# A change to a kernel

A Trainium2 kernel in raw Bass. Each change is traced through the code before it is run; then its result is given, and at the end why.

## The inputs

From the reference program:

~~~python
D_MODEL = 1024
BATCH = 1
SEQ = 512
DEPTH = 2
DEC_BATCH = 8
DEC_SEQ = 16
PAST_LEN = 256
CHUNK = 64
Q_BLOCK = 128
EPS = 1e-6
GLA_HEADS = 4
GLA_DK = 64
GLA_DV = 128
GLA_GATE_RANK = 16
GLA_GATE_NORM = 16.0
MLA_HEADS = 8
MLA_Q_LORA = 384
MLA_KV_LORA = 256
MLA_NOPE = 64
MLA_ROPE = 32
MLA_V = 64
MLA_SCALE = 1.0 / math.sqrt(MLA_NOPE + MLA_ROPE)
ROPE_BASE = 10000.0
MIX_WIDTH = GLA_HEADS * GLA_DV + MLA_HEADS * MLA_V
D_FF = 2816
N_MOD = 9
SPLITS = (GLA_HEADS * GLA_DK, GLA_HEADS * GLA_DK, GLA_HEADS * GLA_DV, GLA_GATE_RANK,
          GLA_HEADS * GLA_DV, MLA_Q_LORA, MLA_KV_LORA, MLA_ROPE)
IN_COLS = GLA_HEADS * (2 * GLA_DK + 2 * GLA_DV) + GLA_GATE_RANK + MLA_Q_LORA + MLA_KV_LORA + MLA_ROPE
kernel_name = 'hymba_gla_mla_macaron_stream'
_drawn_inputs = setup_inputs
def setup_inputs(seed: int = 0) -> dict:
    key = jax.random.key(seed)
    ks = jax.random.split(key, 24)
    def nrm(k, shape, scale=1.0):
        return jax.random.normal(k, shape, jnp.float32) * scale
    return {
        'x_prompt': nrm(ks[0], (BATCH, SEQ, D_MODEL)),
        'x_sample': nrm(ks[1], (DEC_BATCH, DEC_SEQ, D_MODEL)),
        'cache_ckv': nrm(ks[2], (DEPTH, DEC_BATCH, PAST_LEN, MLA_KV_LORA)),
        'cache_kpe': nrm(ks[3], (DEPTH, DEC_BATCH, PAST_LEN, MLA_ROPE)),
        'state_gla': nrm(ks[4], (DEPTH, DEC_BATCH, GLA_HEADS, GLA_DK, GLA_DV), 0.5),
        'c_prompt': nrm(ks[5], (BATCH, D_MODEL)),
        'c_sample': nrm(ks[6], (DEC_BATCH, D_MODEL)),
        'ln_g': 1.0 + nrm(ks[7], (DEPTH, 3, D_MODEL), 0.02),
        'w_ada': nrm(ks[8], (DEPTH, D_MODEL, N_MOD * D_MODEL), 0.3 * D_MODEL ** -0.5),
        'b_ada': nrm(ks[9], (DEPTH, N_MOD * D_MODEL), 0.01),
        'w_ffn1_in': nrm(ks[10], (DEPTH, D_MODEL, 2 * D_FF), D_MODEL ** -0.5),
        'w_ffn1_out': nrm(ks[11], (DEPTH, D_FF, D_MODEL), D_FF ** -0.5),
        'w_ffn2_in': nrm(ks[12], (DEPTH, D_MODEL, 2 * D_FF), D_MODEL ** -0.5),
        'w_ffn2_out': nrm(ks[13], (DEPTH, D_FF, D_MODEL), D_FF ** -0.5),
        'w_in': nrm(ks[14], (DEPTH, D_MODEL, IN_COLS), D_MODEL ** -0.5),
        'w_gk2': nrm(ks[15], (DEPTH, GLA_GATE_RANK, GLA_HEADS * GLA_DK), GLA_GATE_RANK ** -0.5),
        'b_gk2': nrm(ks[16], (DEPTH, GLA_HEADS * GLA_DK), 0.01),
        'gla_norm_g': 1.0 + nrm(ks[17], (DEPTH, GLA_DV), 0.02),
        'mla_qnorm_g': 1.0 + nrm(ks[18], (DEPTH, MLA_Q_LORA), 0.02),
        'w_uq': nrm(ks[19], (DEPTH, MLA_Q_LORA, MLA_HEADS * (MLA_NOPE + MLA_ROPE)), MLA_Q_LORA ** -0.5),
        'mla_kvnorm_g': 1.0 + nrm(ks[20], (DEPTH, MLA_KV_LORA), 0.02),
        'w_ukv': nrm(ks[21], (DEPTH, MLA_KV_LORA, MLA_HEADS * (MLA_NOPE + MLA_V)), MLA_KV_LORA ** -0.5),
        'w_out': nrm(ks[22], (DEPTH, MIX_WIDTH, D_MODEL), MIX_WIDTH ** -0.5),
        'final_g': 1.0 + nrm(ks[23], (D_MODEL,), 0.02),
    }
def setup_inputs(seed=0):
    import zlib
    import numpy as np
    out = dict(_drawn_inputs(seed))
    spreads = {}
    factors = {'b_gk2': 8.0,
     'gla_norm_g': 4.926,
     'mla_qnorm_g': 8.0,
     'mla_kvnorm_g': 2.942,
     'final_g': 2.895}
    for name, (base, spread) in spreads.items():
        noise = np.random.default_rng([zlib.crc32(name.encode()), seed]).standard_normal(out[name].shape)
        drawn = base * np.exp(spread * noise) if base else spread * noise
        out[name] = jnp.asarray(drawn.astype(out[name].dtype))
    for name, factor in factors.items():
        out[name] = (out[name] * factor).astype(out[name].dtype)
    return out
~~~

## The kernel

This version passes the check below. Parts that the changes do not touch are left out, as marked.

~~~python
from contextlib import ExitStack
import concourse.bass as bass
from concourse import mybir
F32 = mybir.dt.float32
F32R = mybir.dt.float32r
ALU = mybir.AluOpType
ACT = mybir.ActivationFunctionType
AX = mybir.AxisListType
P = 128
D = 1024
DC = D // P
SEQ, NDEC, DSEQ, PAST = 512, 8, 16, 256
NT = SEQ + NDEC * DSEQ
HALF = NT // 2
HP1 = SEQ - HALF
NS = 1 + NDEC
DEPTH = 2
NFF = 22
PORT = (8, 8, 6)
PBASE = (0, 8, 16)
FFN_U = 2 * NFF + 3 * DC
MIX_U = 32
MIX_T = DC
OUT_T = 6 * DC + MIX_T
LAYER_U = 2 * FFN_U + MIX_U
TOTAL_U = DEPTH * LAYER_U
LEAD = 4
UW = 8 * P
DV_STEPS = 101
ADA_PRO = 7
ADA_IN = 11
NMOD = 72
EPS = 1e-6
CH, SUB = 64, 16
NCH, NSUB = SEQ // CH, CH // SUB
GH, GK, GV, GR = 4, 64, 128, 16
MH, NOPE, ROPE, MV = 8, 64, 32, 64
QL, KL = 3, 2
MLA_SCALE = (NOPE + ROPE) ** -0.5
GATE_NORM = 16.0
KHAT = [NCH * SUB * i * (i + 1) // 2 for i in range(NSUB + 1)]
SHARP = -1e30
T4 = NT * 4
NPB = 5
U_S, U_GQ, U_GK, U_GOG, U_GV, U_CQ, U_CKV, U_UQ, U_UK, U_UV, U_OUT = 0, 1, 3, 5, 9, 13, 16, 18, 22, 23, 24
class Signal:
    def __init__(self, sem, per_layer):
        self.sem, self.per_layer, self.sent = sem, per_layer, 0
    def send(self, ins):
        ins.then_inc(self.sem, 1)
        self.sent += 1
    def wait(self, eng, l, k):
        assert 0 <= k < self.per_layer
        eng.wait_ge(self.sem, l * self.per_layer + (k + 1))
    def last(self, eng, l):
        self.wait(eng, l, self.sent - 1)
def build(nc, xT, cT, lng, bada, fing, selc, wmain, wada, scanm, gk2_in, gains_in, tri_in, bd_in, seqm_in,
          ident_in, mrow_in, cs_in, ukT, wuv_in, past_kT, past_v, past_pe, s0_in,
          y_out, ckv_out, kpe_out, glap_out, glas_out):
    with ExitStack() as ctx:
        where = [16512]
        def sb(name, shape, dt=F32, at=None):
            n = 4
            for d in shape[1:]:
                n *= d
            if at is None:
                at = where[0]
                where[0] += (n + 31) // 32 * 32
            return nc.alloc_sbuf_tensor_at(name, shape, dt, offset=at), at + (n + 31) // 32 * 32
        def new(name, shape, dt=F32):
            return sb(name, shape, dt)[0]
        def sem(name):
            return ctx.enter_context(nc.semaphore(name))
        bank = [ctx.enter_context(nc.psum_tensor(f"bank{i}", [P, 512], F32)) for i in range(8)]
        ADA_ACC, ADA_SEL = bank[6], bank[7]
        ADA_FIRST = (bank[6], bank[5])
# ... lines 77 to 135 left out
        def in_a(name, shape, at, dt=F32):
            return sb(name, shape, dt, at=arena_a + at)[0]
        def in_b(name, shape, at, dt=F32):
            return sb(name, shape, dt, at=arena_b + at)[0]
        def in_n(name, shape, half, tiles, dt=F32):
            return sb(name, shape, dt, at=n_at + half * DC * T4 + tiles * T4)[0]
# ... lines 142 to 232 left out
        def signal(name, per_layer):
            signals.append(Signal(sem(name), per_layer))
            return signals[-1]
# ... lines 236 to 305 left out
        def unit(l, f, p, k):
            at = 0 if f == 0 else FFN_U + MIX_U
            at += sum(2 * PORT[q] + DC for q in range(p))
            return l * LAYER_U + at + k
        def half_pair(l, f, p, c, s):
            return (l * 2 + f) * 2 * NFF + 2 * (PBASE[p] + c) + s
        def pair(l, f, p, c):
            return (l * 2 + f) * NFF + PBASE[p] + c
        OSPAN = ((0, 512), (512, 1024), (1024, 1280))
        GLA_BANKS = (dict(A=4, AS=5, KT=0, KTS=(7, 0), DS=(1, 2), DSS=(3, 6), O=(4, 5, 7), ST=(1, 2, 3)),
                     dict(A=0, AS=6, KT=1, KTS=(4, 0), DS=(2, 3), DSS=(1, 4), O=(5, 7, 0), ST=(2, 3, 6)))
        QBANKS = ((1, 4), (2, 3), (6, 5), (7, 0)) * 2
        SBANKS, TBANKS = (6, 5, 2, 3), (7, 0)
        def out_tile(l, f, p, m):
            return l * OUT_T + f * (3 * DC + MIX_T) + p * DC + m
        cols = (slice(0, HALF), slice(HALF, NT))
        @block.sync
        def _(sp):
            def load_main(at, s):
                sp.dma_start(raw[s][:], wmain[at]).then_inc(raw_full[s], 16)
            def load_next(at, s):
                sp.wait_ge(wlo_done, at - 1)
                load_main(at, s)
            def load_ada(at, s, ring):
                if ring:
                    sp.wait_ge(alo_done, at + 5 - ring)
                sp.dma_start(araw[s][:], wada[at]).then_inc(ada_full[s], 16)
            sp.dma_start(c_in[:], cT).then_inc(const_in, 16)
            sp.dma_start(b_ada[:], bada).then_inc(const_in, 16)
            sp.dma_start(ln_g[:], lng).then_inc(const_in, 16)
            sp.dma_start(fin_g[:], fing).then_inc(const_in, 16)
            sp.dma_start(sel[:], selc).then_inc(const_in, 16)
            for k in range(8):
                load_ada(k, k, 0)
            sp.dma_start(x[:], xT).then_inc(x_in, 16)
            load_main(0, 0)
            load_main(1, 1)
            for dst, src in ((gains, gains_in), (tri, tri_in), (bd, bd_in),
                             (seqm, seqm_in), (ident, ident_in), (mrow, mrow_in)):
                sp.dma_start(dst[:], src).then_inc(cst_in, 16)
            with sp.Fori(1, ADA_PRO) as i:
                for k in range(8):
                    load_ada(8 * i + k, k, 8)
            for k in (2, 3):
                load_next(k, k % 2)
            with sp.Fori(0, DEPTH) as l:
                for f in range(2):
                    for p in range(3):
                        with sp.Fori(0, PORT[p] // 2) as i:
                            for k in range(4):
                                if f == 0:
                                    load_ada(DEPTH * ADA_PRO * 4 + l * ADA_IN * 4 + (PBASE[p] * 2 + 4 * i) + k, k % 2, 2)
                                load_next(unit(l, f, p, 0) + 4 * i + k + LEAD, k % 2)
                        with sp.Fori(0, DC // 2) as i:
                            for k in range(2):
                                load_next(unit(l, f, p, 2 * PORT[p]) + 2 * i + k + LEAD, k)
                    if f == 0:
                        with sp.Fori(0, MIX_U // 2) as i:
                            for k in range(2):
                                load_next(l * LAYER_U + FFN_U + 2 * i + k + LEAD, k)
            sp.wait_ge(y_done, 2 * DC)
            sp.dma_start(y_out, y_sb[:]).then_inc(y_stored, 16)
            sp.wait_ge(y_stored, 16)
            sp.wait_ge(kv_st, 32 * DEPTH)
            sp.wait_ge(gla_st, 64 * DEPTH)
        @block.gpsimd
        def _(pool):
            def low(at, slot):
                pool.wait_ge(whi_done, at + 1)
                pool.tensor_tensor(w_lo[slot][:], raw[slot % 2][:].rearrange("p (c m) -> p c m", m=P),
                                   w_hi[slot][:].bitcast(F32), ALU.subtract).then_inc(wlo_done, 1)
            def norm_samples(g, wait_x):
                sv = us[:].rearrange("p m (i t) -> p m i t", t=DSEQ)
                wait_x()
                pool.wait_ge(mab_done, 2 * g + 2)
                pool.tensor_tensor(sv, x[:, :, SEQ:NT].rearrange("p m (i t) -> p m i t", t=DSEQ),
                                   mod_a[:, :, 1:NS].unsqueeze(3).broadcast_to((P, DC, NDEC, DSEQ)),
                                   ALU.mult).then_inc(us_step, 1)
                pool.wait_ge(rstd_done, 2 * g + 2)
                pool.wait_ge(us_step, 3 * g + 1)
                pool.tensor_tensor(us[:], us[:], rstd[:, SEQ:NT].unsqueeze(1).broadcast_to((P, DC, P)),
                                   ALU.mult).then_inc(us_step, 1)
                pool.wait_ge(us_step, 3 * g + 2)
                pool.tensor_tensor(sv, sv, mod_b[:, :, 1:NS].unsqueeze(3).broadcast_to((P, DC, NDEC, DSEQ)),
                                   ALU.add).then_inc(us_step, 1)
            for k in range(LEAD):
                low(k, k)
            with pool.Fori(0, DEPTH) as l:
                for n, (first, count) in enumerate(((0, FFN_U), (FFN_U, MIX_U), (FFN_U + MIX_U, FFN_U))):
                    def wait_x():
                        if n == 0:
                            pool.wait_ge(x_in, 16)
                        pool.wait_ge(x_done, l * OUT_T + (0, 3 * DC, 3 * DC + MIX_T)[n] + 1)
                    norm_samples(3 * l + n, wait_x)
                    with pool.Fori(0, count // 4) as i:
                        for k in range(4):
                            low(l * LAYER_U + first + 4 * i + k + LEAD, (k + LEAD) % 4)
        @block.scalar
        def _(act):
            def split_hi(at, at2, slot):
                act.wait_ge(raw_full[slot % 2], 16 * (at2 + 1))
                act.wait_ge(wslot_free, at + 1)
                act.copy(w_hi[slot][:], raw[slot % 2][:].rearrange("p (c m) -> p c m", m=P)).then_inc(whi_done, 1)
            def ada_hi(at, nth, s, ring):
                act.wait_ge(ada_full[s], 16 * (nth + 1))
                act.wait_ge(aslot_free, at + 5 - ring)
                act.copy(a_hi[s % 4][:], araw[s][:].rearrange("p (c m) -> p c m", m=512)).then_inc(ahi_done, 1)
            def square(g, m, wait_x):
                wait_x()
                if m >= 3:
                    act.wait_ge(acc_done, 8 * g + m - 2)
                dst = acc if m == 0 else sq[m % 2]
                act.activation(dst[:], x[:, m, :], ACT.Square).then_inc(sq_done, 1)
            def last_squares(g, at):
                act.wait_ge(acc_done, 8 * g + DC - 3)
                for s in range(2):
                    if at is None:
                        act.wait_ge(x_in, 16)
                    elif s == 0:
                        act.wait_ge(y_free, 2 * at + 5)
                    else:
                        act.wait_ge(x_done, at + 2)
                    act.activation(sq[(DC - 1) % 2][:, cols[s]], x[:, DC - 1, cols[s]], ACT.Square).then_inc(sq_done, 1)
            def norm_rstd(g):
                act.wait_ge(warm_done, g + 1)
                act.activation(warm[:], eps[:], ACT.Sqrt).then_inc(warm_done, 1)
                for s in range(2):
                    act.wait_ge(stat_done, 2 * g + s + 1)
                    act.activation(rms[:, cols[s]], bank[4 + s][:, 0:HALF], ACT.Sqrt,
                                   bias=eps[:, 0:1], scale=1.0 / D).then_inc(rms_done, 1)
            def norm_hi(g):
                for k in range(2 * DC):
                    m, c = k % DC, slice(0, HALF) if k < DC else slice(HALF, SEQ)
                    act.wait_ge(u_done, 2 * DC * g + k + 1)
                    act.activation(n_hi[:, m, c], u[k % 3][:, 0:c.stop - c.start], ACT.Identity,
                                   bias=mod_b[:, m, 0:1]).then_inc(nhi_done, 1)
                    if k == DC:
                        act.wait_ge(us_step, 3 * g + 3)
                        act.copy(n_hi[:, :, SEQ:NT], us[:]).then_inc(nhi_s_done, 1)
            def ffn(l, f):
                for p in range(3):
                    with act.Fori(0, PORT[p] // 2) as i:
                        for q in range(2):
                            if f == 0:
                                for k in range(2):
                                    a = 4 * i + 2 * q + k + l * ADA_IN * 4 + PBASE[p] * 2 + DEPTH * ADA_PRO * 4
                                    a2 = 2 * i + q + l * ADA_IN * 2 + PBASE[p] + ADA_PRO
                                    ada_hi(a, a2, k, 2)
                            for s in range(2):
                                hp = half_pair(l, f, p, 2 * i + q, s)
                                if s == 0:
                                    act.wait_ge(gate_done, pair(l, f, p, 2 * i + q) + 1)
                                else:
                                    act.wait_ge(wslot_free, unit(l, f, p, 0) + 4 * i + 2 * q + 6)
                                act.wait_ge(gate_free, hp + 1)
                                act.activation(sil[s][:], bank[2 * s][:, 0:HALF], ACT.Silu).then_inc(sil_done, 1)
                            for k in range(2):
                                split_hi(unit(l, f, p, 0) + 4 * i + 2 * q + k + LEAD,
                                         l * (LAYER_U // 2) + (unit(0, f, p, 0) + LEAD) // 2 + 2 * i + q, 2 * q + k)
                    for m in range(DC):
                        if p == 2:
                            if m >= 1:
                                square(3 * l + 2 * f + 1, m - 1,
                                       lambda: act.wait_ge(x_done, out_tile(l, f, p, m - 1) + 2))
                            if m == DC - 1:
                                last_squares(3 * l + 2 * f + 1, out_tile(l, f, 2, m))
                        k = 2 * PORT[p] + m
                        split_hi(unit(l, f, p, k) + LEAD, l * (LAYER_U // 2) + (unit(0, f, p, k) + LEAD) // 2, k % 4)
            def mix_act(l):
                def feed(k):
                    split_hi(l * LAYER_U + FFN_U + k + LEAD, l * (LAYER_U // 2) + (FFN_U + k + LEAD) // 2, k % 4)
                def tile_done(s, n, k):
                    if s == 0:
                        proj_mm.wait(act, l, n)
                    else:
                        act.wait_ge(wslot_free, l * LAYER_U + FFN_U + k + 5)
                def exp_decay(dst, src):
                    e_done.send(act.activation(dst, src, ACT.Exp, scale=1.0 / GATE_NORM))
                def query_exps(j):
                    scan_done.wait(act, l, j)
                    if j:
                        qk_ready.wait(act, l, 0)
                    exp_decay(e_b[:], gb[:, j, :])
                    dec.wait(act, l, 3 * j)
                    exp_decay(k_dec[:], k_dec[:])
                def key_exps(j):
                    dec.wait(act, l, 3 * j + 1)
                    exp_decay(k_sub[:], k_sub[:])
                    dec.wait(act, l, 3 * j + 2)
                    exp_decay(k_dec[:], k_dec[:])
                act.wait_ge(n_ready, 2 * DC * (3 * l + 1) + 2 * DC)
                act.wait_ge(ns_ready, 3 * l + 2)
                act.dma_start(scan_m[:], scanm).then_inc(scan_in, 16)
                act.dma_start(w_gk[:], gk2_in[bass.ds(l, 1)].rearrange("l r c -> (l r) c")).then_inc(scan_in, 16)
                act.dma_start(s_s[:], s0_in[bass.ds(2 * l, 1)].rearrange("l p i v -> (l p) i v")).then_inc(s_in, 16)
                bank_of = {U_GQ: (2, 3), U_GQ + 1: (6, 7), U_GK: (4, 5), U_GK + 1: (0, 1)}
                for k in range(U_GQ, U_GOG):
                    if k >= 2:
                        feed(k - 2)
                    dst, j = (gq, k - U_GQ) if k < U_GK else (gk, k - U_GK)
                    for s in range(2):
# ... lines 507 to 509 left out
                for h in range(GH):
                    feed(U_GOG + h - 2)
                    for s in range(2):
                        tile_done(s, 5 + h, U_GOG + h)
                        b = ((2, 3), (6, 7), (4, 5), (0, 1))[h][s]
                        gog_out.send(act.activation(gog[:, h, cols[s]], bank[b][:, 0:HALF], ACT.Silu))
                feed(7)
                feed(8)
                zabs.wait(act, l, 0)
                soft_e.send(act.activation(soft[:], soft[:], ACT.Exp))
                soft_e.last(act, l)
                soft_e.send(act.activation(soft[:], soft[:], ACT.Ln, bias=ones[:, 0:1]))
                feed(9)
                feed(10)
                query_exps(0)
                feed(11)
                for c in range(QL):
                    if c:
                        feed(U_CQ + c - 2)
                    for s in range(2):
                        tile_done(s, 9 + c, U_CQ + c)
                        b = ((3, 6), (7, 4), (5, 0))[c][s]
                        cq_out.send(act.copy(cq[:, c, cols[s]], bank[b][:, 0:HALF]))
                feed(U_CKV - 2)
                key_exps(0)
                feed(U_CKV - 1)
                act.wait_ge(wslot_free, l * LAYER_U + FFN_U + U_CKV + 1 + 5)
                for c in range(QL + KL):
# ... lines 538 to 552 left out
                for i in range(4):
                    b = bank[(1, 2, 3, 6)[i]][:, 0:HALF]
                    lrs.wait(act, l, i)
                    lrs.send(act.activation(b, b, ACT.Exp, scale=-0.5))
                feed(16)
                feed(17)
                for c in range(QL):
                    lat_n.wait(act, l, 2 * c + 1)
# ... lines 561 to 609 left out
                for h in range(MH):
                    if h % 2 == 0:
                        if h < 4:
                            feed(U_UQ + h // 2)
                    for s in range(2):
                        if h % 2 and s:
                            act.wait_ge(wslot_free, l * LAYER_U + FFN_U + U_UQ + h // 2 + 5)
                        else:
                            q_mm.wait(act, l, 3 * (h // 2) + 2 * (h % 2) + s)
                        if h == 0 and s == 0:
                            o_mm.wait(act, l, 5)
                        qh_out.send(act.mul(q_h[0:NOPE, h, cols[s]], bank[QBANKS[h][s]][0:NOPE, 0:HALF], MLA_SCALE))
                feed(20)
                for hp in range(4):
                    if hp < 3:
# ... lines 625 to 629 left out
                    kh_out.send(act.copy(k_h[0:NOPE, 2 * hp + 1, :], b[NOPE:P, :]))
                feed(21)
                feed(22)
                feed(23)
                kpe_done.wait(act, l, 1)
                act.dma_start(kpe_out[bass.ds(l, 1)].rearrange("l r n -> (l r) n"), kg[NOPE:96, :]).then_inc(kv_st, 16)
# ... lines 636 to 640 left out
                def load_keys(i):
                    n = i % NPB
                    if i >= NPB:
                        s_mm.wait(act, l, i - NPB)
                    at = l * NDEC + i
                    for dst, src in ((pk_t[n][:], past_kT[bass.ds(at, 1)].rearrange("a p c n -> (a p) c n")),
                                     (pp_t[n][NOPE:96, :], past_pe[bass.ds(at, 1)].rearrange("a p n -> (a p) n"))):
                        act.dma_start(dst, src).then_inc(keys_in[n], 16)
                def load_values(i):
                    n = i % NPB
                    if i >= NPB:
                        ol_mm.wait(act, l, i - NPB)
                    act.dma_start(pv[n][:], past_v[bass.ds(l * NDEC + i, 1)].rearrange("a p c n -> (a p) c n"))\
                        .then_inc(vals_in[n], 16)
# ... lines 655 to 668 left out
                for it in range(40 + 6):
# ... lines 670 to 694 left out
                        t_mm.wait(act, l, jt)
                        if jt < NDEC:
                            if jt >= 2:
                                ol_mm.wait(act, l, jt - 2)
                            pt_out.send(act.copy(pt_s[jt % 2][:], b[:, 0:3 * P].rearrange("p (c t) -> p c t", t=P)))
                        else:
                            qt = (jt - NDEC) % 4
                            if jt >= NDEC + 3:
                                pv_mm.wait(act, l, jt - NDEC - 3)
                            pt_out.send(act.copy(pt_p[jt % 3][:, 0:qt + 1, :],
                                                 b[:, 0:P * (qt + 1)].rearrange("p (c t) -> p c t", t=P)))
                    if NPB <= it + 4 < NDEC:
                        load_keys(it + 4)
                    if NPB <= it + 1 < NDEC:
                        load_values(it + 1)
                    if it == NDEC + 7:
                        uv_mm.wait(act, l, 0)
                        ohi_out.send(act.copy(o_hi[:, 4:8, SEQ:NT], bank[1][:, :].rearrange("p (c t) -> p c t", t=P)))
                    hp = (it - 5 - NDEC - 7) // 8
                    if it == NDEC + 8 * hp + 12 and 0 <= hp < 4:
                        pv_mm.wait(act, l, 8 * hp + 7)
                        ohi_out.send(act.copy(o_hi[:, 4 + hp, 0:SEQ], bank[(4, 1)[hp % 2]][:, :]))
                for m in range(DC):
                    if m >= 1:
                        square(3 * l + 2, m - 1, lambda: act.wait_ge(x_done, l * OUT_T + 3 * DC + m - 1 + 2))
                    if m < 6:
                        feed(24 + m)
                last_squares(3 * l + 2, l * OUT_T + 3 * DC + DC - 1)
                for k in (30, 31):
                    feed(k)
            act.sem_inc(warm_done, 1)
            act.wait_ge(const_done, 1)
            act.wait_ge(const_in, 80)
            act.activation(c_sil[:], c_in[:], ACT.Silu).then_inc(csil_done, 1)
            for k in range(8):
                ada_hi(k, 0, k, 4)
            for m in range(DC - 1):
                square(0, m, lambda: act.wait_ge(x_in, 16))
            last_squares(0, None)
            with act.Fori(1, ADA_PRO) as i:
                for k in range(8):
                    ada_hi(8 * i + k, i, k, 4)
            for k in range(LEAD):
                split_hi(k, k // 2, k)
            with act.Fori(0, DEPTH) as l:
                norm_rstd(3 * l)
                norm_hi(3 * l)
                ffn(l, 0)
                norm_rstd(3 * l + 1)
                norm_hi(3 * l + 1)
                mix_act(l)
                norm_rstd(3 * l + 2)
                norm_hi(3 * l + 2)
                ffn(l, 1)
            norm_rstd(3 * DEPTH)
        @block.tensor
        def _(pe):
            pe.sem_inc(wslot_free, 4)
            pe.sem_inc(aslot_free, 4)
            def mm3(out, w, c, r_hi, r_lo, first, last):
                pe.matmul(out, w_hi[w][:, c, :], r_hi, start=first, stop=False)
                pe.matmul(out, w_hi[w][:, c, :], r_lo, start=False, stop=False)
                return pe.matmul(out, w_lo[w][:, c, :], r_hi, start=False, stop=last)
            def ada_unit(at, k, s, dst=ADA_ACC):
                pe.wait_ge(alo_done, at + 5)
                for c in range(2):
                    for w in (a_hi, a_lo):
                        mm = pe.matmul(dst[:, :], c_st[:, 2 * k + c, :], w[s][:, c, :],
                                       start=(k == 0 and c == 0 and w is a_hi),
                                       stop=(k == 3 and c == 1 and w is a_lo))
                mm.then_inc(aslot_free, 1)
            def ada_first(t):
                pe.wait_ge(ev_done, t + 1)
            def ada_select(t):
                pe.wait_ge(ev_done, t + 2)
                for j in range(4):
                    mm = pe.matmul(ADA_SEL[:, j * NS:(j + 1) * NS], ev[:, j * P:(j + 1) * P], sel[:],
                                   start=True, stop=True)
                mm.then_inc(sel_done, 1)
            def stats(g):
                for s in range(2):
                    pe.wait_ge(acc_done, 8 * g + 7 + s)
                    pe.matmul(bank[4 + s][:, 0:HALF], ones[:], acc[:, cols[s]], start=True, stop=True)\
                        .then_inc(stat_done, 1)
            def tokens_in(g, s, c):
                if s == 1 and c == 0:
                    pe.wait_ge(ns_ready, g + 1)
                pe.wait_ge(n_ready, 2 * DC * g + s * DC + c + 1)
            def ffn(l, f):
                g = 3 * l + 2 * f
                for p in range(3):
                    def body(i, g=None):
                        for q in range(2):
                            t = DEPTH * ADA_PRO + l * ADA_IN + PBASE[p] // 2 + i
                            for s in range(2):
                                pe.wait_ge(gate_free, half_pair(l, f, p, 2 * i + q, s) + 1)
                                if q == 0 and s == 1:
                                    pe.wait_ge(y_free, 4 + 2 * out_tile(l, f, p, 0))
                                order = [(w, c) for w in range(2) for c in range(DC)]
                                if g is not None and q == 0:
                                    order.sort(key=lambda wc: wc[1])
                                for w, c in order:
                                    if s == 0 and c == 0:
                                        pe.wait_ge(wlo_done, unit(l, f, p, 0) + 4 * i + 2 * q + w + 1)
                                    if g is not None and q == 0 and w == 0:
                                        tokens_in(g, s, c)
                                    mm = mm3(bank[2 * s + w][:, 0:HALF], 2 * q + w, c, n_hi[:, c, cols[s]],
                                             n_lo[:, c, cols[s]], c == 0, c == DC - 1)
                                    if c == DC - 1 and s == 1:
                                        mm.then_inc(wslot_free, 1)
                                    elif c == DC - 1 and w == 1:
                                        mm.then_inc(gate_done, 1)
                                if s == 1 - q and f == 0:
                                    if q == 0:
                                        ada_first(t)
                                    for k in range(2):
                                        ada_unit(4 * t + 2 * q + k, 2 * q + k, k)
                            if f == 0 and q == 1:
                                ada_select(t)
                    if p == 0:
                        body(0, g)
                    with pe.Fori(int(p == 0), PORT[p] // 2) as i:
                        body(i)
                    for m in range(DC):
                        slot = (2 * PORT[p] + m) % 4
                        pe.wait_ge(wlo_done, unit(l, f, p, 2 * PORT[p] + m) + 1)
                        for s in range(2):
                            pe.wait_ge(y_free, 2 * out_tile(l, f, p, m) + s + 1)
                            dst = bank[4 + s] if m % 2 == 0 else bank[2 + s]
                            for c in range(PORT[p]):
                                if m == 0 and c in (0, PORT[p] - 1):
                                    cc = PORT[p] - 2 if c == 0 else PORT[p] - 1
                                    pe.wait_ge(h_ready, half_pair(l, f, p, cc, s) + 3)
                                mm = mm3(dst[:, 0:HALF], slot, c, h_hi[:, c, cols[s]], h_lo[:, c, cols[s]],
                                         c == 0, c == PORT[p] - 1)
                            mm.then_inc(wslot_free if s else out_done, 1)
            def mix_pe(l):
                def unit_in(k):
                    pe.wait_ge(wlo_done, l * LAYER_U + FFN_U + k + 1)
                def tile(k, n, chunks, first, r_hi, r_lo, banks, waits, s0):
                    slot = k % 4
                    for s in range(2):
                        for sg, w in waits[s]:
                            sg.wait(pe, l, w)
                        for c in range(chunks):
                            mm = mm3(bank[banks[s]][:, 0:HALF], slot, first + c, r_hi[:, c, cols[s]], r_lo[:, c, cols[s]],
                                     c == 0, c == chunks - 1)
                        if s == 1 and first + chunks == n:
                            mm.then_inc(wslot_free, 1)
                        else:
                            s0.send(mm)
                def proj(k, banks, waits):
                    unit_in(k)
                    tile(k, DC, DC, 0, n_hi, n_lo, banks, waits, proj_mm)
# ... lines 849 to 872 left out
                for q in range(4):
                    unit_in(U_GV + q)
                    slot = (U_GV + q) % 4
                    for t in range(5):
# ... lines 877 to 881 left out
                        for c in range(2):
                            wh = w_hi[slot][:, 4 * c:4 * c + 4, :]
                            wl = w_lo[slot][:, 4 * c:4 * c + 4, :]
                            pe.matmul(out[:, :], n_hi[:, 2 * q + c, tok], wh, start=(q == 0 and c == 0), stop=False)
                            pe.matmul(out[:, :], n_hi[:, 2 * q + c, tok], wl, start=False, stop=False)
                            mm = pe.matmul(out[:, :], n_lo[:, 2 * q + c, tok], wh, start=False,
                                           stop=(q == 3 and c == 1))
                        if t == 4:
                            mm.then_inc(wslot_free, 1)
# ... lines 891 to 999 left out
                def gla_stats(j):
                    b = GLA_BANKS[j]
                    for i, (c0, c1) in enumerate(OSPAN):
                        osq.wait(pe, l, 3 * j + i)
                        if j == 0:
                            ds_out.wait(pe, l, (0, 1, 2)[i])
                        else:
                            ds_out.wait(pe, l, (4, 5, 5)[i])
                            att_out.wait(pe, l, 3)
                            kds_out.wait(pe, l, 1)
                        ost_mm.send(pe.matmul(bank[b["ST"][i]][:, 0:c1 - c0], ones[:], o_sq[:, c0:c1],
                                              start=True, stop=True))
# ... lines 1012 to 1111 left out
                def transposes(it):
                    b = bank[TBANKS[it % 2]]
                    p_norm.wait(pe, l, it)
                    if it >= 2:
                        pt_out.wait(pe, l, it - 2)
                    else:
                        vm_out.wait(pe, l, 2 + it)
                    src, n = (p_s[it % 4], 3) if it < NDEC else (p_p[it % 4], (it - NDEC) % 4 + 1)
                    for c in range(n):
                        mm = pe.transpose(b[:, c * P:(c + 1) * P], src[:, c * P:(c + 1) * P], ident[:])
                    t_mm.send(mm)
                def values(it):
# ... lines 1124 to 1141 left out
                    hp, r0 = h // 2, MV * (h % 2)
                    if h % 2 == 0 and qt == 0:
                        sg, w = ((ol_out, 7), (olo, 4), (olo, 5), (olo, 6))[hp]
                        sg.wait(pe, l, w)
# ... lines 1146 to 1182 left out
            def ada_pair(i):
                for n in range(DEPTH):
                    t = DEPTH * i + n
                    for k in range(4):
                        ada_unit(4 * t + k, k, k, ADA_FIRST[n])
                        if k == 1 and not (n == 0 and isinstance(i, int)):
                            ada_select(t - 1)
            ada_pair(0)
            with pe.Fori(1, ADA_PRO) as i:
                ada_pair(i)
            ada_select(DEPTH * ADA_PRO - 1)
            pe.wait_ge(cst_in, 16 * 6)
            stats(0)
# ... lines 1196 to 1203 left out
        def _(dve):
# ... lines 1205 to 1210 left out
            def ada_lo(at, s):
                dve.wait_ge(ahi_done, at + 1)
                dve.tensor_tensor(a_lo[s % 4][:], araw[s][:].rearrange("p (c m) -> p c m", m=512),
                                  a_hi[s % 4][:].bitcast(F32), ALU.subtract).then_inc(alo_done, 1)
            def ada_evict(t, src=ADA_ACC):
                dve.wait_ge(aslot_free, 4 * t + 8)
                dve.tensor_copy(ev[:], src[0:2 * NS, :]).then_inc(ev_done, 1)
            def ada_bias(t, l, f4):
                dve.wait_ge(sel_done, t + 1)
                dve.tensor_tensor(mods[:, l, f4, :], ADA_SEL[:, 0:4 * NS].rearrange("p (j n) -> p j n", n=NS),
                                  b_ada[:, l, f4].unsqueeze(2).broadcast_to((P, 4, NS)), ALU.add)\
                    .then_inc(mod_done, 1)
            def root(g, s):
                dve.wait_ge(rms_done, 2 * g + s + 1)
                dve.reciprocal(rstd[:, cols[s]], rms[:, cols[s]]).then_inc(rstd_done, 1)
            def mod_ab(l, k, ready):
                dve.wait_ge(mod_done, ready)
                dve.scalar_tensor_tensor(out=mod_a[:], in0=mods[:, l, 24 * k + 8:24 * k + 16, :], scalar=1.0,
                                         in1=ln_g[:, l, k, :].unsqueeze(2).broadcast_to((P, DC, NS)),
                                         op0=ALU.add, op1=ALU.mult).then_inc(mab_done, 1)
                dve.tensor_copy(mod_b[:], mods[:, l, 24 * k:24 * k + 8, :]).then_inc(mab_done, 1)
# ... lines 1232 to 1238 left out
                def span(k):
                    return slice(0, HALF) if k < DC else slice(HALF, SEQ)
                def lo(k):
                    c = span(k)
                    dve.wait_ge(nhi_done, 2 * DC * g + k + 1)
                    dve.scalar_tensor_tensor(out=n_lo[:, k % DC, c], in0=u[k % 3][:, 0:c.stop - c.start],
                                             scalar=mod_b[:, k % DC, 0:1], in1=n_hi[:, k % DC, c].bitcast(F32),
                                             op0=ALU.add, op1=ALU.subtract).then_inc(n_ready, 1)
# ... lines 1247 to 1280 left out
            def add_square(g, m):
                dve.wait_ge(sq_done, 9 * g + m + 1)
                if m > 1:
                    dve.wait_ge(acc_done, 8 * g + m - 1)
                dve.tensor_tensor(acc[:], acc[:], sq[m % 2][:], ALU.add).then_inc(acc_done, 1)
            def add_last_square(g, s):
                dve.wait_ge(sq_done, 9 * g + DC + s)
                dve.wait_ge(acc_done, 8 * g + DC - 2 + s)
                dve.tensor_tensor(acc[:, cols[s]], acc[:, cols[s]], sq[(DC - 1) % 2][:, cols[s]], ALU.add)\
                    .then_inc(acc_done, 1)
            def ffn(l, f):
                for p in range(3):
                    with dve.Fori(0, PORT[p] // 2) as i:
                        t = DEPTH * ADA_PRO + l * ADA_IN + PBASE[p] // 2 + i
                        for q in range(2):
                            if f == 0:
                                for k in range(2):
                                    ada_lo(4 * t + 2 * q + k, k)
                            for s in range(2):
                                if f == 0 and q == 1 and s == 1:
                                    ada_evict(t)
                                hp = half_pair(l, f, p, 2 * i + q, s)
                                dve.wait_ge(sil_done, hp + 1)
                                dve.wait_ge(h_ready, hp + 1)
                                dve.tensor_tensor(hf[s][:], sil[s][:], bank[2 * s + 1][:, 0:HALF], ALU.mult)\
                                    .then_inc(gate_free, 1)
                                dve.wait_ge(gate_free, hp + 3)
                                hid = bass.ds(2 * i + q, 1)
                                dve.tensor_copy(h_hi[:, hid, cols[s]], hf[s][:].unsqueeze(1)).then_inc(hhi_done, 1)
                                dve.wait_ge(hhi_done, hp + 1)
                                dve.tensor_tensor(h_lo[:, hid, cols[s]], hf[s][:].unsqueeze(1),
                                                  h_hi[:, hid, cols[s]].bitcast(F32), ALU.subtract)\
                                    .then_inc(h_ready, 1)
                        if f == 0:
                            ada_bias(t, l, bass.ds(4 * ADA_PRO + 4 * (PBASE[p] // 2) + 4 * i, 4))
                    if p == 0:
                        dve.wait_ge(modg_done, 3 * l + 2 * f + 1)
                    if p == 2 and f == 0:
                        mod_ab(l, 1, DEPTH * ADA_PRO + ADA_IN + l * ADA_IN)
                    for m in range(DC):
                        y = bank[4:6] if m % 2 == 0 else bank[2:4]
                        g = 3 * l + 2 * f + 1
                        residual(out_tile(l, f, p, m), m, *y, unit(l, f, p, 2 * PORT[p] + m),
                                 (lambda: add_square(g, DC - 2), lambda: add_last_square(g, 0))
                                 if p == 2 and m == DC - 1 else ())
                        if p == 2 and 2 <= m < DC - 1:
                            add_square(g, m - 1)
                add_last_square(g, 1)
            def mix_dve(l):
                def own(ins):
                    dv.send(ins)
                    dv.last(dve, l)
                def used(k):
                    dve.wait_ge(wslot_free, l * LAYER_U + FFN_U + k + 5)
# ... lines 1335 to 1501 left out
                def gla_finish(j):
                    b = GLA_BANKS[j]
                    for i, (c0, c1) in enumerate(OSPAN):
                        orn.wait(dve, l, 6 * j + 3 + i)
                        o_mul.send(dve.tensor_tensor(o_sq[:, c0:c1], bank[b["O"][i]][:, 0:c1 - c0], o_rs[:, c0:c1],
                                                     ALU.mult))
                        o_mul.last(dve, l)
                        t0, n = (0, 256, 512)[i], (c1 - c0) // 2
                        t = gog[:, 2 * j:2 * j + 2, t0:t0 + n]
                        gla_fin.send(dve.scalar_tensor_tensor(out=t, in0=o_sq[:, c0:c1].rearrange("p (h t) -> p h t", h=2),
                                                              scalar=gain[:, 2:3], in1=t, op0=ALU.mult, op1=ALU.mult))
# ... lines 1513 to 1524 left out
                def rope(lo, hi, c, dst, scale, sg):
                    own(dve.scalar_tensor_tensor(out=r_t[NOPE:96, 0:HALF], in0=hi, scalar=scale, in1=cs[96:P, c],
                                                 op0=ALU.mult, op1=ALU.mult))
                    own(dve.scalar_tensor_tensor(out=dst, in0=lo, scalar=scale, in1=cs[NOPE:96, c],
                                                 op0=ALU.mult, op1=ALU.mult))
                    sg.send(dve.tensor_tensor(dst, dst, r_t[NOPE:96, 0:HALF], ALU.add))
                    sg.last(dve, l)
                for s in range(2):
                    rope(kg[NOPE:96, cols[s]], kg[96:P, cols[s]], cols[s], kg[NOPE:96, cols[s]], 1.0, kpe_done)
                for h in range(MH):
                    for s in range(2):
                        if h % 2 and s:
                            used(U_UQ + h // 2)
                        else:
# ... lines 1539 to 1618 left out
            def ada_pair(i):
                for n in range(DEPTH):
                    t = DEPTH * i + n
                    late = not (n == 0 and isinstance(i, int))
                    for k in range(4):
                        ada_lo(4 * t + k, 4 * n + k)
                        if k == 1 and late:
                            ada_evict(t - 1, ADA_FIRST[1 - n])
                    if late:
                        ada_bias(t - 1, 1 - n, bass.ds(4 * (i - 1 + n), 4))
# ... lines 1629 to 1656 left out
def layout(inputs):
    import numpy as np
    f = {k: np.ascontiguousarray(np.asarray(v)) for k, v in inputs.items()}
    def feat(a):
        return np.ascontiguousarray(a.T.reshape(-1, P, a.shape[0]).transpose(1, 0, 2))
    def chunked(w):
        return w.reshape(-1, P, w.shape[1]).transpose(1, 0, 2)
    def tiles(w):
        c = chunked(w)
        k = c.shape[1]
        u = c.reshape(P, k, -1, P).transpose(2, 0, 1, 3).reshape(-1, P, k * P)
        return np.pad(u, ((0, 0), (0, 0), (0, UW - k * P)))
# ... lines 1669 to 1674 left out
    a["selc"] = np.tile(np.eye(NS, dtype=np.float32), (2, 1))
# ... lines 1676 to 1726 left out
SWAP = list(range(ROPE // 2, ROPE)) + list(range(ROPE // 2))
def shape_constants():
# ... lines 1729 to 1738 left out
    cs[NOPE:96] = np.tile(np.cos(ang), (2, 1))
# ... lines 1740 to 1750 left out
_INS = ["xT", "cT", "lng", "bada", "fing", "selc", "wmain", "wada", "scanm", "gk2", "gains", "tri",
        "bd", "seqm", "ident", "mrow", "cs", "ukT", "wuv", "pastkT", "pastv", "pastpe", "s0"]
def kernel(**inputs):
# ... lines 1754 to 1760 left out
    args = [nc.dram_tensor(f"in_{n}", a[n].shape, mb.dt.from_np(a[n].dtype), kind="ExternalInput").ap() for n in _INS]
    outs = (("y", (P, DC, NT)), ("ckv", (DEPTH, P, KL, NT)), ("kpe", (DEPTH, ROPE, NT)),
            ("glap", (2 * DEPTH, P, GV)), ("glas", (2 * DEPTH, P, NDEC, GV)))
    out_aps = [nc.dram_tensor(n, s, mb.dt.float32, kind="ExternalOutput").ap() for n, s in outs]
# ... lines 1765 to 1776 left out
~~~

## The check

Each version is built for the chip and then run in the instruction-level simulator with its race detector on. The run must end, and the outputs must be finite and agree with the reference within bounds. A version can fail by a data race, a semaphore race, a deadlock, NaN or inf, wrong values, a read of memory that it has not written, or a refusal by the build. The simulator fills memory that was never written with NaN and refuses most reads of bytes that still belong to an earlier tile. The race detector takes semaphore waits and drains, with what follows from them, as order. Queue order serves between TensorE's matmuls and transposes, except in the row-tile case below; on another engine it does not order a compute instruction's write after an earlier compute instruction's read, whatever the distance. It also counts as data races, when nothing orders them, two engines on one PSUM bank and 32-partition quadrant, reads included; two matmuls from different row tiles of one tiling mode into one bank and quadrant; and two Pool instructions in which different Q7 cores both read or both write the same 16 partitions, the cores being counted from each operand's start partition. A wait on an engine's compute instruction covers its earlier compute instructions. Most reads of SBUF or PSUM bytes last written under another tensor's name are refused, padding included.

## Change 1, to the kernel above

~~~diff
--- before.py
+++ after.py
@@ -444,13 +444,14 @@
                         act.copy(n_hi[:, :, SEQ:NT], us[:]).then_inc(nhi_s_done, 1)
             def ffn(l, f):
                 for p in range(3):
+                    def ada_in(i, q):
+                        for k in range(2):
+                            ada_hi(4 * i + 2 * q + k + l * ADA_IN * 4 + PBASE[p] * 2 + DEPTH * ADA_PRO * 4,
+                                   2 * i + q + l * ADA_IN * 2 + PBASE[p] + ADA_PRO, k, 2)
                     with act.Fori(0, PORT[p] // 2) as i:
                         for q in range(2):
-                            if f == 0:
-                                for k in range(2):
-                                    a = 4 * i + 2 * q + k + l * ADA_IN * 4 + PBASE[p] * 2 + DEPTH * ADA_PRO * 4
-                                    a2 = 2 * i + q + l * ADA_IN * 2 + PBASE[p] + ADA_PRO
-                                    ada_hi(a, a2, k, 2)
+                            if f == 0 and q == 0:
+                                ada_in(i, 0)
                             for s in range(2):
                                 hp = half_pair(l, f, p, 2 * i + q, s)
                                 if s == 0:
@@ -459,6 +460,8 @@
                                     act.wait_ge(wslot_free, unit(l, f, p, 0) + 4 * i + 2 * q + 6)
                                 act.wait_ge(gate_free, hp + 1)
                                 act.activation(sil[s][:], bank[2 * s][:, 0:HALF], ACT.Silu).then_inc(sil_done, 1)
+                            if f == 0 and q == 0:
+                                ada_in(i, 1)
                             for k in range(2):
                                 split_hi(unit(l, f, p, 0) + 4 * i + 2 * q + k + LEAD,
                                          l * (LAYER_U // 2) + (unit(0, f, p, 0) + LEAD) // 2 + 2 * i + q, 2 * q + k)
@@ -469,6 +472,7 @@
                                        lambda: act.wait_ge(x_done, out_tile(l, f, p, m - 1) + 2))
                             if m == DC - 1:
                                 last_squares(3 * l + 2 * f + 1, out_tile(l, f, 2, m))
+                                norm_rstd(3 * l + 2 * f + 1)
                         k = 2 * PORT[p] + m
                         split_hi(unit(l, f, p, k) + LEAD, l * (LAYER_U // 2) + (unit(0, f, p, k) + LEAD) // 2, k % 4)
             def mix_act(l):
@@ -719,9 +723,10 @@
                         square(3 * l + 2, m - 1, lambda: act.wait_ge(x_done, l * OUT_T + 3 * DC + m - 1 + 2))
                     if m < 6:
                         feed(24 + m)
+                feed(30)
                 last_squares(3 * l + 2, l * OUT_T + 3 * DC + DC - 1)
-                for k in (30, 31):
-                    feed(k)
+                norm_rstd(3 * l + 2)
+                feed(31)
             act.sem_inc(warm_done, 1)
             act.wait_ge(const_done, 1)
             act.wait_ge(const_in, 80)
@@ -731,22 +736,21 @@
             for m in range(DC - 1):
                 square(0, m, lambda: act.wait_ge(x_in, 16))
             last_squares(0, None)
+            for k in range(2):
+                split_hi(k, 0, k)
             with act.Fori(1, ADA_PRO) as i:
                 for k in range(8):
                     ada_hi(8 * i + k, i, k, 4)
-            for k in range(LEAD):
+            for k in range(2, LEAD):
                 split_hi(k, k // 2, k)
+            norm_rstd(0)
             with act.Fori(0, DEPTH) as l:
-                norm_rstd(3 * l)
                 norm_hi(3 * l)
                 ffn(l, 0)
-                norm_rstd(3 * l + 1)
                 norm_hi(3 * l + 1)
                 mix_act(l)
-                norm_rstd(3 * l + 2)
                 norm_hi(3 * l + 2)
                 ffn(l, 1)
-            norm_rstd(3 * DEPTH)
         @block.tensor
         def _(pe):
             pe.sem_inc(wslot_free, 4)
~~~

### Trace

1. The diff, hunk by hunk.
 - `ffn` on ACT, first hunk: the `ada_hi` pair becomes `ada_in(i, q)`, and only `ada_in(i, 0)` stays at the head of the trip. It touches `araw[0..1]`, `a_hi[0..1]`, `ada_full[0..1]`, `aslot_free`, `ahi_done`.
 - Second hunk: `ada_in(i, 1)` now stands after the q=0 Silus and before the q=0 `split_hi` pair.
 - Third hunk: `norm_rstd(3 * l + 2 * f + 1)` follows `last_squares`, before the last `split_hi`. It touches `warm`, `eps`, `rms`, banks 4 and 5, `warm_done`, `stat_done`, `rms_done`.
 - `mix_act` tail: `feed(30)` comes before `last_squares`, and `norm_rstd(3 * l + 2)` comes before `feed(31)`.
 - Prologue: `split_hi(0,0,0)` and `split_hi(1,0,1)` precede the ada loop, 2 and 3 follow it, then `norm_rstd(0)`. The calls in the layer loop are gone.

2. Indices of `ada_in`. Old `a` is `4*i + 2*q + k + l*ADA_IN*4 + PBASE[p]*2 + DEPTH*ADA_PRO*4`, and the new first argument is the same sum. Old `a2` is likewise unchanged. For l=0, p=0, i=0, units 56 and 57 belong to q=0 with `nth` 7, and units 58 and 59 belong to q=1 with `nth` 8. The order of units on ACT stays 56, 57, 58, 59, so `ahi_done` counts are intact.

3. What does the moved `ada_in(0, 1)` need from PE? `act.wait_ge(aslot_free, at + 5 - ring)` with ring 2 gives 61 for unit 58. `pe.sem_inc(wslot_free, 4)` has a partner `pe.sem_inc(aslot_free, 4)`, so 61 means 57 units done, that is, unit 56. PE runs units 56 and 57 at `if s == 1 - q and f == 0`, with q=0 and s=1, after the s=1 gate matmuls. Those need `wlo_done` for main units 0 and 1, split in the prologue. `ada_unit` then needs `alo_done` for 56 and 57, from `ada_lo` at the head of the DVE trip, fed by `ada_in(0, 0)`. `ada_first` needs the eviction of tile 13, which the prologue provides as far as the printed lines show. The `aslot_free` wait therefore closes.

4. What does it need from the sync queue? `act.wait_ge(ada_full[s], 16 * (nth + 1))` with `nth` 8 asks for 144 on both slots, the ninth load of each. Slot 0 was loaded by units 0, 8, ..., 48 (seven), then 56, then 58. Slot 1 was loaded by 1, 9, ..., 49, then 57, then 59. So ACT must see the loads of 58 and 59 before it passes `ada_in(0, 1)`.

5. The sync trip for l=0, f=0, p=0, i=0, each k being `load_ada(...)` then `load_next(unit(l, f, p, 0) + 4 * i + k + LEAD, k % 2)`:
 - k=0: load_ada 56, then load_next(4), which waits `wlo_done` >= 3.
 - k=1: load_ada 57, then load_next(5), which waits `wlo_done` >= 4.
 - k=2: load_ada 58, waiting `alo_done` >= 61, which is the lo half of unit 56; then load_next(6), which waits `wlo_done` >= 5.
 - k=3: load_ada 59, then load_next(7).
 The load of 59 is thus behind the wait `wlo_done` >= 5 on the same queue.

6. Can `wlo_done` reach 5 at that time? The printed increment is Pool's `low(at, slot)`, one per main unit. PE's wait `wlo_done, unit + 1` shows that the count carries no head start, and so does `load_next`: unit 6 shares `raw[0]` with unit 4 and must follow `low(4)`, the fifth increment. `low(4)` begins with `pool.wait_ge(whi_done, at + 1)`, value 5. The fifth `whi_done` is `split_hi(4, ...)` on ACT.

7. Where is `split_hi(4)` now? The prologue splits 0, 1, 2, 3 (2 early, 2 late, four in all). In the trip i=0, q=0, the lines `for k in range(2): split_hi(unit(l, f, p, 0) + 4 * i + 2 * q + k + LEAD, ...)` give units 4 and 5. They now stand after `ada_in(i, 1)`. ACT waits there for unit 59, sync waits at load_next(6) for `low(4)`, and Pool waits for `split_hi(4)`, which is behind ACT's wait.

8. Does the cycle close before the change? The old order was Silu 0, Silu 1, split 4, split 5, then the `ada_hi` of 58 and 59. With split 4 done, `low(4)` gave `wlo_done` 5, load_next(6) passed, and 59 could be loaded, since split 4 stood ahead of ACT's wait for it. The old order agrees with the sync order; the new one inverts it for unit 59.

9. Could 59 already be in `araw[1]` by another path? The only `load_ada` calls are the first eight, the `Fori(1, ADA_PRO)` loop (units 8 to 55) and the layer loop. Unit 59 comes from the layer loop alone. `ada_full[1]` stands at 16 × 8 = 128 after unit 57, below 144. The Trainium skill's DMA page says that DMA engines do not wait on semaphores and that any semaphore wait happens on the issuing sequencer, before dispatch; the sync queue issues in program order, so load_ada 59 cannot go out ahead of its earlier wait.

10. Does ACT reach that point? Before it come the first `ada_in(0, 0)`, needing loads 56 and 57. Load_ada 57 follows load_next(4), `wlo_done` >= 3, met by the prologue splits 0 to 3. The Silu waits are `gate_done` and `wslot_free` 6, both from PE's units 0 and 1. Unit 58 passes: `alo_done` 61 follows from unit 56, and load_next(5) has its 4. ACT then stops at unit 59's `ada_full[1]` on every schedule.

11. The prologue. `split_hi(0, 0, 0)` waits `raw_full[0]` >= 16 and `wslot_free` >= 1. The sync queue issues `load_main(0, 0)` and `load_main(1, 1)` before its ada loop, and PE adds 4 to `wslot_free` first. Units 2 and 3 need `load_next` after sync's ada loop, which ACT's ada loop serves; they stay behind it. No stop arises here. Whether `w_hi` shares bytes with any `araw` slot is decided in left-out lines and not assumed.

12. The moved `norm_rstd`. For f=0 it takes g=3l+1, for f=1 g=3l+3, in the mix 3l+2, and 0 before the loop: 0 to 6 each once and in order, so `warm_done` >= g+1 holds. `stat_done` needs PE's stats, behind `acc_done` from the last squares, which precede it on ACT. PE's unit m=7 was split four units earlier, so the still missing `split_hi` is not in that chain. `stat_done` also covers PE's earlier matmuls. The PE calls of `stats` after the first are left out.

13. The mix tail. `feed(30)` needs mix unit 30 finished, out tile 6. `square(3*l+2, 6)` already waited for that tile's `x_done`, so the moved feed waits for nothing that depends on `last_squares`. That hunk closes.

14. Weighing. The wait cycle of steps 5 to 7 is certain and falls in the first trip of the first layer's first feed-forward: ACT holds for `ada_full[1]` 144, sync for `wlo_done` 5, Pool for `whi_done` 5. The other hunks show no fault in the printed lines. The forecast is a hang.

Verdict before the run: it deadlocks (chance of passing: 2 in 100).

### Result

The version deadlocked.

~~~text
DeadlockException: Deadlock detected!
simulate(): machine quiescent with 15 timeline(s) still parked — deadlock:
  Core 0: ACT waits for SP, SP waits for PL, PL waits for ACT.
  The program has branches, so an instruction said to be still to come may never run.
  Core 0: ACT is stuck at I-15656 (FusedRegOps, just before kernel.py:412): ada_full1 (Sem106) is 128 and must be >= 144. SP I-349 (DMACopy, kernel.py:332) adds 16 on each pass of its loop, and SP is stuck in that loop at I-15575; 5 more instructions would add to it.
  Core 0: SP is stuck at I-15575 (FusedRegOps, just before kernel.py:325): wlo_done (Sem103) is 4 and must be >= 5. PL I-1023 (TensorTensor, kernel.py:375) would add 1, but PL is stuck at it; 11 more instructions would add to it.
  Core 0: PL is stuck at I-1023 (TensorTensor, kernel.py:375): whi_
~~~

## Trying a fix

Steps 5 to 7 found it: ACT holds at `ada_full1` 128 of 144, SP at `wlo_done` 4 of 5, and PL at `whi_` (message cut). `ada_in(i, 1)` before the q=0 splits set it off; a repair must put the first split ahead of it.

~~~diff
--- before.py
+++ after.py
@@ -461,9 +461,9 @@
                                 act.wait_ge(gate_free, hp + 1)
                                 act.activation(sil[s][:], bank[2 * s][:, 0:HALF], ACT.Silu).then_inc(sil_done, 1)
-                            if f == 0 and q == 0:
-                                ada_in(i, 1)
                             for k in range(2):
                                 split_hi(unit(l, f, p, 0) + 4 * i + 2 * q + k + LEAD,
                                          l * (LAYER_U // 2) + (unit(0, f, p, 0) + LEAD) // 2 + 2 * i + q, 2 * q + k)
+                                if f == 0 and q == 0 and k == 0:
+                                    ada_in(i, 1)
                     for m in range(DC):
                         if p == 2:
~~~

Unit 4 is split after PE frees slot 0. Pool then raises `wlo_done` to 5, SP passes `load_next(6)` and loads unit 59, so ACT passes. Unit 5 needs only `load_next(5)`, already issued. Later trips shift all counts alike, and the order of units on ACT is kept. The deadlock may have hidden a fault in the moved `norm_rstd` calls, whose PE and DVE partners are partly left out; their printed waits close, so a pass is likely. Chance of passing: 85 in 100.

The patched version passed the check.

The run confirms the repair in the simulator, not on a chip. The patch cures the fault; it gives up starting `ada_in(i, 1)` ahead of the first q=0 split. "a repair must put the first split ahead of it" is too strong: `load_ada` of unit 59 could precede `load_next(6)` on SP. "Unit 5 needs only `load_next(5)`" omits its `wslot_free` wait, 6. The other hunks ran only together.

## Why change 1 failed

A wait for a DMA closes only if everything that the issuing queue must pass before that load can finish without work placed behind the wait. Before the change, ACT split main units 4 and 5 ahead of the second `ada_hi` pair, which protected these lines. The rule comes from the code's waits and each queue's program order, with the DMA page's point from step 9. By that rule a chip would hang too (not run).

The trace in hindsight. The forecast was right, by the reported cause; steps 4 to 8 decided it and hold. Step 10's list of the Silu waits is incomplete: it leaves out `act.wait_ge(gate_free, hp + 1)`. DVE raises that count, and for these two Silus a head start of 2 meets it, as DVE's wait `hp + 3` right after its own increment implies; the line that gives the head start is not printed. The message shows ACT past both Silus, so the forecast does not suffer. The patched version carries the moved `norm_rstd`, the early prologue splits and `feed(30)` unaltered and passes, which settles in the simulator the doubts left to unprinted lines in steps 11 and 12.

To carry over. When a wait for a DMA is moved earlier on one engine, list what the issuing queue must pass before that load, and check that none of it depends on work the move has put behind the wait.
